# A change to a kernel

A Trainium2 kernel in Tile. Each change is traced through the code before it is run; then its result is given, and at the end why.

## The inputs

From the reference program:

~~~python
D_MODEL = 1024
BATCH = 1
SEQ = 1024
DEPTH = 1
MEM_LEN = 256
HEAD_DIM = 128
ATTN_HEADS = 6
ATTN_KV_HEADS = 2
ATTN_GROUP = ATTN_HEADS // ATTN_KV_HEADS
WINDOW = 128
BLOCK = 128
ROPE_DIM = HEAD_DIM // 4
ROPE_THETA = 500000.0
LRU_WIDTH = 768
LRU_BLOCKS = 6
LRU_BLOCK_W = LRU_WIDTH // LRU_BLOCKS
CONV_WIDTH = 4
CONV_LEFT = CONV_WIDTH // 2
LRU_C = 8.0
MEM_HEADS = 4
N_BRANCH = 3
PEER_HEADS = 8
PEER_KEYS = 128
PEER_EXPERTS = PEER_KEYS * PEER_KEYS
PEER_QDIM = 256
PEER_HALF = PEER_QDIM // 2
PEER_TOPK = 16
PEER_CHUNK = 128
EPS = 1e-6
NEG_INF = -1e30
ATTN_Q_W = ATTN_HEADS * HEAD_DIM
ATTN_KV_W = ATTN_KV_HEADS * HEAD_DIM
MEM_Q_W = MEM_HEADS * HEAD_DIM
GATE_W = N_BRANCH * D_MODEL
IN_W = ATTN_Q_W + 2 * ATTN_KV_W + 2 * LRU_WIDTH + MEM_Q_W + GATE_W
kernel_name = "hybrid_swa_rglru_mem_peer_encoder"
~~~

The reference program's inputs, by name, type and shape:

~~~text
x: float32 [1, 1024, 1024]
mem: float32 [1, 256, 1024]
positions: int32 [1, 1024]
g_mix: float32 [1, 1024]
g_mem: float32 [1, 1024]
w_in: float32 [1, 1024, 6400]
gate_b: float32 [1, 3072]
attn_sink: float32 [1, 6]
conv_w: float32 [1, 4, 768]
conv_b: float32 [1, 768]
lru_wr: float32 [1, 2, 6, 128, 128]
lru_br: float32 [1, 2, 768]
lru_wi: float32 [1, 2, 6, 128, 128]
lru_bi: float32 [1, 2, 768]
lru_lambda: float32 [1, 2, 768]
w_mem_kv: float32 [1, 1024, 1024]
p_attn: float32 [1, 768, 1024]
p_lru: float32 [1, 768, 1024]
p_mem: float32 [1, 512, 1024]
w_out: float32 [1, 1024, 1024]
g_ffn: float32 [1, 1024]
w_peer_q: float32 [1, 1024, 2048]
peer_sub_keys: float32 [1, 8, 2, 128, 128]
peer_u: float32 [1, 16384, 1024]
peer_v: float32 [1, 16384, 1024]
g_final: float32 [1024]
~~~

## The kernel

This version passes the check below. Parts that the changes do not touch are left out, as marked.

~~~python
from contextlib import ExitStack
import numpy as np
import concourse.bass as bass
import concourse.tile as tile
from concourse import mybir
from concourse._compat import with_exitstack
F32 = mybir.dt.float32
F32R = mybir.dt.float32r
BF = mybir.dt.bfloat16
I32 = mybir.dt.int32
U32 = mybir.dt.uint32
AF = mybir.ActivationFunctionType
OP = mybir.AluOpType
AX = mybir.AxisListType
PSUM = bass.MemoryType.PSUM
DRAM = bass.MemoryType.DRAM
T = 1024
D = 1024
DC = D // 128
NT = T // 128
M = 256
HD = 128
SCALE = HD ** -0.5
NEG = -1e30
EPS = 1e-6
NE = 16384
GROUPS = [("d", 3), ("d", 2), ("g", 3)]
HP = 3000
WB = {0: (4, 3), 1: (4, 3), 2: (4, 2)}
NHELD = 4
LO_A, LO_B, LO_U, LO_V = "PV", "P", "P", "P"
UB = 5
RB = 2
SB = 2
GQ = 4
TG = 32
CQ, CK, CV, CX, CL, CM, CG = 0, 6, 8, 10, 16, 22, 26
BOUND = []
LENS = []
# ... lines 40 to 45 left out
NCAND = _p
@with_exitstack
def encoder_layer(ctx, tc, x, mem, pos, g_mix, g_mem, w_in, gate_b, sink, conv_w, conv_b, lru_wr, lru_br,
                  lru_wi, lru_bi, lam, w_mem, p_all, w_out, g_ffn_c, g_ffn_r, w_pq, subk, u_tab, u_t, v_tab,
                  g_final, inv_freq, sgn, bounds, out):
    nc = tc.nc
    tiles = []
    for kind, n in GROUPS:
        tiles += [kind] * n
    assert len(tiles) == NT
    ND = tiles.count("d")
    consts = ctx.enter_context(tc.tile_pool(name="consts", bufs=1, side="right"))
    small = ctx.enter_context(tc.tile_pool(name="small", bufs=4, side="right"))
    pes = ExitStack()
    pmm = pes.enter_context(tc.tile_pool(name="pmm", bufs=4, space=PSUM))
    ptr = pes.enter_context(tc.tile_pool(name="ptr", bufs=2, space=PSUM))
    pss = pes.enter_context(tc.tile_pool(name="pss", bufs=2, space=PSUM))
    dram = ctx.enter_context(tc.tile_pool(name="dram", bufs=1, space=DRAM))
    br_d = dram.tile([16, 128, T], F32, name="br_d")
    xn_d = dram.tile([NT, 128, D], F32, name="xn_d")
    h2_d = dram.tile([NT, 128, D], F32, name="h2_d")
    ht_d = dram.tile([2, 128, DC, T], F32, name="ht_d")
    NTG = ND * 128 // TG
    if ND:
        g_d = dram.tile([NTG, 128, 128, TG], F32, name="g_d")
    def const(name, shape, src, dt=F32, eng=None):
        t = consts.tile(shape, dt, name=name)
        (eng or nc.sync).dma_start(t, src)
        return t
    jp = consts.tile([128, 128], I32, name="jp")
    nc.gpsimd.iota(jp, pattern=[[1, 128]], base=0, channel_multiplier=-1)
    ident = consts.tile([128, 128], F32, name="ident")
    nc.vector.tensor_scalar(ident, jp, 0.0, None, op0=OP.is_equal)
    iota_f = consts.tile([128, 128], F32, name="iota_f")
# ... lines 80 to 83 left out
    rx = consts.tile([128, NT], F32, name="rx")
    def rsqrt(v, n, pool, y=None):
        if y is None:
            y = pool.tile([128, n], F32, name="rs_y")
        t = pool.tile([128, n], F32, name="rs_t")
        nc.vector.tensor_scalar(y.bitcast(I32), v.bitcast(I32), -0.5, 1597463007.0, op0=OP.mult, op1=OP.add)
        for _ in range(3):
            nc.vector.tensor_mul(t, y, y)
            nc.vector.scalar_tensor_tensor(t, t, -0.5, v, op0=OP.mult, op1=OP.mult)
            nc.vector.scalar_tensor_tensor(y, t, 1.5, y, op0=OP.add, op1=OP.mult)
        return y
    def rms(xts, junks, pool=None, to=None):
        pool = pool or small
        n = len(xts)
        v = pool.tile([128, n], F32, name="vv")
        for k in range(n):
            nc.scalar.activation(junks[k], xts[k], AF.Square, accum_out=v[:, k:k + 1])
        nc.vector.tensor_scalar(v, v, 1.0 / D, EPS, op0=OP.mult, op1=OP.add)
        return rsqrt(v, n, pool, to)
    def mm3(ps, terms, first=True, last=True):
        n = len(terms)
        for k, (lh, ll, rh, rl) in enumerate(terms):
            s = first and k == 0
            e = last and k == n - 1
            nc.tensor.matmul(ps, lh, rh, start=s, stop=False)
            nc.tensor.matmul(ps, lh, rl, start=False, stop=False)
            nc.tensor.matmul(ps, ll, rh, start=False, stop=e)
    turn = {}
    wbufs = [2, 2]
    def split(hi, lo, raw, engines):
        nc.scalar.activation(hi, raw, AF.Copy)
        k = turn[engines] = turn.get(engines, -1) + 1
        eng = nc.gpsimd if engines[k % len(engines)] == "P" else nc.vector
        eng.tensor_sub(lo, raw, hi)
    def load_w(pool, src, engines, nc_=DC):
        raw = pool.tile([128, DC, 128], F32, name="w_raw", bufs=wbufs[0])
        nc.sync.dma_start(raw[:, :nc_], src)
        hi = pool.tile([128, DC, 128], F32R, name="w_hi", bufs=wbufs[1])
        lo = pool.tile([128, DC, 128], F32R, name="w_lo", bufs=wbufs[1])
        split(hi[:, :nc_], lo[:, :nc_], raw[:, :nc_], engines)
        return hi, lo
    def load_w256(pool, wide, src0, src1, engines):
        hi = wide.tile([128, DC, 256], F32R, name="wv_hi", bufs=1)
        lo = wide.tile([128, DC, 256], F32R, name="wv_lo", bufs=1)
        for k, src in enumerate((src0, src1)):
            raw = pool.tile([128, DC, 128], F32, name="w_raw", bufs=wbufs[0])
            nc.sync.dma_start(raw, src)
            split(hi[:, :, k * 128:(k + 1) * 128], lo[:, :, k * 128:(k + 1) * 128], raw, engines)
        return hi, lo
    def transposed(xs, gcol, hi, lo):
        n = len(xs)
        for dc in range(DC):
            p = ptr.tile([128, n, 128], F32, name="tr")
            for k in range(n):
                nc.tensor.transpose(p[:, k], xs[k][:, dc * 128:(dc + 1) * 128], ident)
            pv = p.rearrange("p a b -> p (a b)")
            nc.scalar.activation(hi[:, dc], pv, AF.Copy, scale=gcol[:, dc:dc + 1])
            nc.vector.scalar_tensor_tensor(lo[:, dc], pv, gcol[:, dc:dc + 1], hi[:, dc], op0=OP.mult,
                                           op1=OP.subtract)
    def normed(pool, srcs, to=None, have=None):
        n = len(srcs)
        xt = [pool.tile([128, D], F32, name="xin", bufs=n) for _ in srcs]
        xs = [pool.tile([128, D], F32, name="xs", bufs=n) for _ in srcs]
        for k in range(n):
            nc.sync.dma_start(xt[k], srcs[k])
        r = have if have is not None else rms(xt, xs, to=to)
        for k in range(n):
            nc.vector.tensor_scalar(xs[k], xt[k], r[:, k:k + 1], None, op0=OP.mult)
        return xs
    with ExitStack() as pa:
        ah = pa.enter_context(tc.tile_pool(name="ah", bufs=1, side="left"))
        wp = pa.enter_context(tc.tile_pool(name="wpa", bufs=2, side="left"))
        h_hi = ah.tile([128, DC, T], F32R, name="h_hi")
        h_lo = ah.tile([128, DC, T], F32R, name="h_lo")
        with tc.tile_pool(name="xa", bufs=2, side="left", reuse_waits="tile") as xa:
# ... lines 159 to 165 left out
        def proj(src, evac, wide=2):
            hi, lo = load_w(wp, src, LO_A)
            for nh in range(2):
                ps = pmm.tile([128, 512], F32, name="mm")
                sl = slice(nh * 512, (nh + 1) * 512)
                mm3(ps, [(hi[:, dc], lo[:, dc], h_hi[:, dc, sl], h_lo[:, dc, sl]) for dc in range(DC)])
                evac(ps, sl)
        mk = pa.enter_context(tc.tile_pool(name="memkv", bufs=1, side="left", reuse_waits="tile"))
        km = mk.tile([128, 4, M], F32, name="km")
        vm = mk.tile([128, 2, 512], F32, name="vm")
        with tc.tile_pool(name="memx", bufs=1, side="left", reuse_waits="tile") as mp:
            m_hi = mp.tile([128, DC, M], F32R, name="m_hi")
            m_lo = mp.tile([128, DC, M], F32R, name="m_lo")
            xs = normed(mp, [mem[k * 128:(k + 1) * 128] for k in range(2)])
            transposed(xs, gmem, m_hi, m_lo)
            for h in range(4):
                hi, lo = load_w(wp, w_mem[h], LO_A)
                ps = pmm.tile([128, M], F32, name="mm")
                mm3(ps, [(hi[:, dc], lo[:, dc], m_hi[:, dc], m_lo[:, dc]) for dc in range(DC)])
                nc.scalar.activation(km[:, h], ps, AF.Copy)
            for q in range(2):
                hi, lo = load_w256(wp, mp, w_mem[4 + 2 * q], w_mem[5 + 2 * q], LO_A)
                for mb in range(2):
                    ps = pmm.tile([128, 256], F32, name="mm")
# ... lines 190 to 192 left out
        with tc.tile_pool(name="lru", bufs=1, side="left", reuse_waits="tile") as lp, \
                tc.tile_pool(name="lruc", bufs=1, side="left", reuse_waits="tile") as lc:
            wr = lc.tile([128, 2, 6, 128], F32, name="wr")
            nc.sync.dma_start(wr, lru_wr)
            wi = lc.tile([128, 2, 6, 128], F32, name="wi")
            nc.sync.dma_start(wi, lru_wi)
            cw = lc.tile([128, 6, 4], F32, name="cw")
            nc.sync.dma_start(cw, conv_w)
            cb = lc.tile([128, 6], F32, name="cb")
            nc.sync.dma_start(cb, conv_b)
            rb = lc.tile([128, 3, 12], F32, name="rb")
# ... lines 204 to 206 left out
            hb = lc.tile([128, 2, 12], F32, name="hb")
            nc.vector.tensor_scalar(hb, rb[:, 0:2], 0.5, None, op0=OP.mult)
            sp = lc.tile([128, 6, 12], F32, name="sp")
# ... lines 210 to 225 left out
            for b in range(6):
                xp = lp.tile([128, T + 3], F32, name="xp")
# ... lines 228 to 230 left out
                xc = lp.tile([128, T], F32, name="xc", bufs=2)
# ... lines 232 to 234 left out
                gl = lp.tile([128, T], F32, name="gl", bufs=2)
                proj(w_in[CL + b], lambda ps, sl: nc.scalar.activation(gl[:, sl], ps, AF.Gelu_apprx_tanh))
                hs = []
                for d in range(2):
                    c = d * 6 + b
                    tr = lp.tile([128, T], F32, name="l_r", bufs=2)
                    ti = lp.tile([128, T], F32, name="l_i", bufs=2)
                    for wt, dst, k in ((wr, tr, 0), (wi, ti, 1)):
                        for nh in range(2):
                            ps = pss.tile([128, 512], F32, name="ss")
# ... lines 245 to 247 left out
                    th = lp.tile([128, T], F32, name="l_t", bufs=2)
                    nc.scalar.activation(th, tr, AF.Tanh, scale=sp2[:, c:c + 1], bias=sp2[:, c:c + 1])
                    nc.scalar.activation(tr, tr, AF.Exp, scale=sp4n[:, c:c + 1], bias=sp4n[:, c:c + 1])
                    aa = lp.tile([128, T], F32, name="l_a", bufs=2)
# ... lines 252 to 267 left out
        aq = pa.enter_context(tc.tile_pool(name="aq", bufs=1, side="left", reuse_waits="tile"))
        qT = aq.tile([128, 8, T], F32, name="qT")
        vt = aq.tile([128, NT, 256], F32, name="vt")
        with tc.tile_pool(name="rope", bufs=1, side="left", reuse_waits="tile") as rp:
            pi = rp.tile([32, T], I32, name="pi")
            nc.sync.dma_start(pi, pos.to_broadcast([32, T]))
            cosT = rp.tile([32, T], F32, name="cosT")
            sinT = rp.tile([32, T], F32, name="sinT")
            ang = rp.tile([32, T], F32, name="ang")
            fr = rp.tile([32, 2], F32, name="fr")
# ... lines 278 to 281 left out
            n1 = rp.tile([32, T], F32, name="n1")
            n2 = rp.tile([32, T], F32, name="n2")
# ... lines 284 to 307 left out
            for h in (6, 7, 0, 1, 2, 3, 4, 5):
                def ev(ps, sl, h=h):
                    nc.scalar.activation(qT[:, h, sl], ps, AF.Copy)
                proj(w_in[CQ + h], ev)
                rot = rp.tile([32, T], F32, name="rot", bufs=2)
# ... lines 313 to 318 left out
            for t in range(NT):
                ps = pmm.tile([128, 256], F32, name="mm")
# ... lines 321 to 323 left out
        mp = pa.enter_context(tc.tile_pool(name="mema", bufs=1, side="left", reuse_waits="tile"))
        qm = mp.tile([128, 4, T], F32, name="qm")
        for h in range(4):
            proj(w_in[CM + h], lambda ps, sl, h=h: nc.scalar.activation(qm[:, h, sl], ps, AF.Copy))
        with tc.tile_pool(name="att", bufs=2, side="left", reuse_waits="tile") as ap:
            maskb = ap.tile([128, 384], F32, name="maskb", bufs=1)
# ... lines 330 to 332 left out
            snk = ap.tile([128, 6], F32, name="snk", bufs=1)
            nc.sync.dma_start(snk, sink.to_broadcast([128, 6]))
            for n in range(NT):
                b0, b1 = max(0, n - 1), min(NT, n + 2)
                W = (b1 - b0) * 128
                off = (b0 - (n - 1)) * 128
                qs = slice(n * 128, (n + 1) * 128)
                for kv in range(2):
                    sp_ = ap.tile([128, 3, 384], F32, name="sp_")
                    for g in range(3):
                        ps = pss.tile([128, 384], F32, name="ss")
# ... lines 344 to 346 left out
                    st = small.tile([128, 5, 3], F32, name="st")
# ... lines 348 to 360 left out
                    po = pmm.tile([128, 384], F32, name="mm")
                    for s in range(b1 - b0):
                        p = ptr.tile([128, 3, 128], F32, name="tr")
                        for g in range(3):
                            nc.tensor.transpose(p[:, g], sp_[:, g, s * 128:(s + 1) * 128], ident)
                        pt = ap.tile([128, 384], F32, name="pt", bufs=3)
# ... lines 367 to 369 left out
                    ob = ap.tile([128, 3, 128], F32, name="ob")
                    nc.vector.tensor_copy(ob.rearrange("p a b -> p (a b)"), po)
                    nc.sync.dma_start(br_d[kv * 3:kv * 3 + 3, :, qs].rearrange("c p t -> p c t"), ob)
        for n in range(NT):
            qs = slice(n * 128, (n + 1) * 128)
            sm = mp.tile([128, 4, M], F32, name="sm", bufs=2)
            st = small.tile([128, 3, 4], F32, name="stm")
            for hh in range(2):
                ps = pss.tile([128, 2, M], F32, name="ss")
                for k in range(2):
                    nc.tensor.matmul(ps[:, k], qm[:, 2 * hh + k, qs], km[:, 2 * hh + k], start=True, stop=True)
                nc.vector.tensor_reduce(out=st[:, 0, 2 * hh:2 * hh + 2], in_=ps, axis=AX.X, op=OP.max)
                nc.vector.tensor_scalar(st[:, 0, 2 * hh:2 * hh + 2], st[:, 0, 2 * hh:2 * hh + 2], -SCALE, None, op0=OP.mult)
                for k in range(2):
                    h = 2 * hh + k
                    nc.scalar.activation(sm[:, h], ps[:, k], AF.Exp, scale=SCALE, bias=st[:, 0, h:h + 1],
                                         accum_out=st[:, 1, h:h + 1])
            nc.vector.reciprocal(st[:, 2], st[:, 1])
            for h in range(4):
                nc.vector.tensor_scalar(sm[:, h], sm[:, h], st[:, 2, h:h + 1], None, op0=OP.mult)
            po = pmm.tile([128, 4, 128], F32, name="mm")
            pts = []
            for mb in range(2):
                p = ptr.tile([128, 4, 128], F32, name="tr")
                for h in range(4):
                    nc.tensor.transpose(p[:, h], sm[:, h, mb * 128:(mb + 1) * 128], ident)
                pt = mp.tile([128, 4, 128], F32, name="ptm", bufs=4)
# ... lines 397 to 402 left out
            ob = mp.tile([128, 4, 128], F32, name="obm", bufs=2)
            nc.vector.tensor_copy(ob, po)
            nc.sync.dma_start(br_d[12:16, :, qs].rearrange("c p t -> p c t"), ob)
    keep = ctx.enter_context(tc.tile_pool(name="keep", bufs=1, side="right", reuse_waits="tile"))
    mkes = ExitStack()
    mk = mkes.enter_context(tc.tile_pool(name="mk", bufs=1, side="left", reuse_waits="tile"))
    grb = mk.tile([128, D], F32, name="grb")
    nc.sync.dma_start(grb, g_ffn_r.to_broadcast([128, D]))
    gbv = mk.tile([128, 24], F32, name="gbv")
    nc.sync.dma_start(gbv, gate_b)
    nc.vector.tensor_scalar(gbv, gbv, 0.5, None, op0=OP.mult)
    skt = mk.tile([128, 16, 128], F32, name="skt")
    nc.sync.dma_start(skt, subk)
    bndf = mk.tile([128, 48], F32, name="bndf")
    nc.sync.dma_start(bndf, bounds.to_broadcast([128, 48]))
    bnd = mk.tile([128, 3, 16], BF, name="bnd")
    nc.vector.tensor_copy(bnd.rearrange("p a b -> p (a b)"), bndf)
    NR = ND * 128
    h2_hi = keep.tile([128, DC, NR], F32R, name="h2_hi")
    h2_lo = keep.tile([128, DC, NR], F32R, name="h2_lo")
    route = {}
    def top_keys(rt, v1, ix, sc):
        s2 = rt.tile([128, 128], F32, name="s2", bufs=2)
        nc.vector.max(out=v1[:, 0:8], in_=sc)
        nc.vector.max_index(ix[:, 0:8], v1[:, 0:8], sc)
        nc.vector.match_replace(out=s2, in_to_replace=v1[:, 0:8], in_values=sc, imm_value=-3e38)
        nc.vector.max(out=v1[:, 8:16], in_=s2)
        nc.vector.max_index(ix[:, 8:16], v1[:, 8:16], s2)
    def routing(rt, t, v1, ix):
        ixf = rt.tile([128, 8, 2, 16], BF, name="ixf")
        nc.vector.tensor_copy(ixf.rearrange("p a b c -> p (a b) c"), ix)
        vv = v1.rearrange("p (a b) c -> p a b c", b=2)
        cand = rt.tile([128, 8, NCAND], F32, name="cand")
        o = 0
        for a in range(8):
            n = LENS[a]
            nc.vector.tensor_add(cand[:, :, o:o + n], vv[:, :, 0, a:a + 1].to_broadcast([128, 8, n]), vv[:, :, 1, 0:n])
            o += n
        nc.vector.tensor_add(cand[:, :, o:o + 8], vv[:, :, 0, 8:16], vv[:, :, 1, 0:1].to_broadcast([128, 8, 8]))
        bv = rt.tile([128, 8, 16], F32, name="bv")
        bp = rt.tile([128, 8, 16], U32, name="bp")
        for h in range(8):
            c2 = rt.tile([128, NCAND], F32, name="c2", bufs=2)
            nc.vector.max(out=bv[:, h, 0:8], in_=cand[:, h])
            nc.vector.max_index(bp[:, h, 0:8], bv[:, h, 0:8], cand[:, h])
            nc.vector.match_replace(out=c2, in_to_replace=bv[:, h, 0:8], in_values=cand[:, h], imm_value=-3e38)
            nc.vector.max(out=bv[:, h, 8:16], in_=c2)
            nc.vector.max_index(bp[:, h, 8:16], bv[:, h, 8:16], c2)
        bpf = rt.tile([128, 8, 16], BF, name="bpf")
        nc.vector.tensor_copy(bpf, bp)
        ge = rt.tile([128, 8, 16, 15], BF, name="ge")
        nc.vector.tensor_tensor(ge, bpf[:, :, :, None].to_broadcast([128, 8, 16, 15]),
                                bnd[:, 0, 0:15][:, None, None, :].to_broadcast([128, 8, 16, 15]), op=OP.is_ge)
        gx = rt.tile([128, 8, 16, 16], BF, name="gx")
        dif = rt.tile([128, 8, 15], BF, name="dif")
        nc.vector.tensor_sub(dif, ixf[:, :, 0, 1:16], ixf[:, :, 0, 0:15])
        sel = (keep if tiles[t] == "g" else mk).tile([128, 3, 128], F32, name=f"sel{t}")
        fi = sel[:, 0].rearrange("p (a b) -> p a b", a=8)
        fj = sel[:, 1].rearrange("p (a b) -> p a b", a=8)
        gt = sel[:, 2].rearrange("p (a b) -> p a b", a=8)
        gxv = gx[:, :, :, 0:15]
        nc.vector.tensor_mul(gxv, ge, dif[:, :, None, :].to_broadcast([128, 8, 16, 15]))
        nc.vector.tensor_reduce(out=fi, in_=gxv, axis=AX.X, op=OP.add)
        nc.vector.tensor_add(fi, fi, ixf[:, :, 0, 0:1].to_broadcast([128, 8, 16]))
        nc.vector.tensor_mul(gxv, ge, bnd[:, 1, 0:15][:, None, None, :].to_broadcast([128, 8, 16, 15]))
        st = rt.tile([128, 8, 16], F32, name="stt")
        stb = rt.tile([128, 8, 16], BF, name="stb")
        nc.vector.tensor_reduce(out=st, in_=gxv, axis=AX.X, op=OP.add)
        nc.vector.tensor_sub(stb, bpf, st)
        nc.vector.tensor_tensor(gx, stb[:, :, :, None].to_broadcast([128, 8, 16, 16]),
                                bnd[:, 2][:, None, None, :].to_broadcast([128, 8, 16, 16]), op=OP.is_equal)
        nc.vector.tensor_mul(gx, gx, ixf[:, :, 1, :][:, :, None, :].to_broadcast([128, 8, 16, 16]))
        nc.vector.tensor_reduce(out=fj, in_=gx, axis=AX.X, op=OP.add)
        nc.vector.tensor_sub(gt, bv, bv[:, :, 0:1].to_broadcast([128, 8, 16]))
        nc.scalar.activation(sel[:, 2], sel[:, 2], AF.Exp)
        sm = rt.tile([128, 2, 8], F32, name="gsm")
        nc.vector.tensor_reduce(out=sm[:, 0], in_=gt, axis=AX.X, op=OP.add)
        nc.vector.reciprocal(sm[:, 1], sm[:, 0])
        nc.vector.tensor_mul(gt, gt, sm[:, 1][:, :, None].to_broadcast([128, 8, 16]))
        route[t] = sel
    def merge_group(gi, t0, n, kind, r0):
        N = n * 128
        reg = slice(r0 * 128, r0 * 128 + N)
        tok = slice(t0 * 128, t0 * 128 + N)
        wbufs[:] = WB[gi]
        def pool(name, bufs=1):
            return tc.tile_pool(name=name, bufs=bufs, side="left", reuse_waits="tile")
        with pool("wpb", 2) as wq, pool("mgm") as mm_:
            mg = mm_.tile([128, DC, N], F32, name="mg")
            if kind == "d":
                hh, hl = h2_hi[:, :, reg], h2_lo[:, :, reg]
            else:
                hh = mm_.tile([128, DC, N], F32R, name="hh")
                hl = mm_.tile([128, DC, N], F32R, name="hl")
            with tc.high_priority(offset=HP):
                nc.sync.dma_start(hh.bitcast(F32), ht_d[0, :, :, tok])
                nc.sync.dma_start(hl.bitcast(F32), ht_d[1, :, :, tok])
            with pool("mg1") as s1:
                for br, c0, ncx in ((1, 6, 6), (0, 0, 6), (2, 12, 4)):
                    bts = []
                    for c in range(ncx):
                        raw = s1.tile([128, N], F32, name="b_raw", bufs=2)
                        nc.sync.dma_start(raw, br_d[c0 + c, :, tok])
                        bt = s1.tile([128, 2, N], F32R, name="b_hl", bufs=7)
                        split(bt[:, 0], bt[:, 1], raw, "V")
                        bts.append(bt)
                    for f in range(DC):
                        hi, lo = load_w(wq, w_in[CG + br * 8 + f], LO_B)
                        pg = pmm.tile([128, N], F32, name="mm")
                        mm3(pg, [(hi[:, dc], lo[:, dc], hh[:, dc], hl[:, dc]) for dc in range(DC)])
                        sg = s1.tile([128, N], F32, name="sg", bufs=2)
                        nc.scalar.activation(sg, pg, AF.Tanh, scale=0.5, bias=gbv[:, br * 8 + f:br * 8 + f + 1])
                        hi, lo = load_w(wq, p_all[f, :, c0:c0 + ncx], LO_B, ncx)
                        pp = pmm.tile([128, N], F32, name="mm")
                        mm3(pp, [(hi[:, c], lo[:, c], bts[c][:, 0], bts[c][:, 1]) for c in range(ncx)])
                        if br == 1:
                            nc.vector.scalar_tensor_tensor(mg[:, f], sg, 1.0, pp, op0=OP.add, op1=OP.mult)
                        else:
                            nc.vector.scalar_tensor_tensor(sg, sg, 1.0, pp, op0=OP.add, op1=OP.mult)
                            nc.vector.tensor_add(mg[:, f], mg[:, f], sg)
            with pool("mg2") as s2:
                xn = s2.tile([128, n, D], F32, name="xn")
                for k in range(n):
                    nc.sync.dma_start(xn[:, k], x[(t0 + k) * 128:(t0 + k + 1) * 128])
                with pool("mgh") as sh:
                    mh = sh.tile([128, DC, N], F32R, name="mh")
                    ml = sh.tile([128, DC, N], F32R, name="ml")
                    for f in range(DC):
                        nc.scalar.activation(mh[:, f], mg[:, f], AF.Copy, scale=0.5)
                        nc.vector.scalar_tensor_tensor(ml[:, f], mg[:, f], 0.5, mh[:, f], op0=OP.mult, op1=OP.subtract)
                    for f in range(DC):
                        hi, lo = load_w(wq, w_out[f], LO_B)
                        ps = pmm.tile([128, N], F32, name="mm")
                        mm3(ps, [(hi[:, dc], lo[:, dc], mh[:, dc], ml[:, dc]) for dc in range(DC)])
                        ev = sh.tile([128, N], F32, name="ev", bufs=2)
                        nc.scalar.activation(ev, ps, AF.Copy)
                        p = ptr.tile([128, n, 128], F32, name="tr")
# ... lines 540 to 543 left out
                with pool("mgx") as sx:
                    xss = [sx.tile([128, D], F32, name="xs", bufs=n) for k in range(n)]
                    r = rms([xn[:, k] for k in range(n)], xss)
                    for k in range(n):
                        xs = xss[k]
                        nc.vector.tensor_scalar(xs, xn[:, k], r[:, k:k + 1], None, op0=OP.mult)
                        nc.sync.dma_start(xn_d[t0 + k], xn[:, k])
                        if kind == "g":
                            h2 = sx.tile([128, D], F32, name="h2")
                            nc.vector.tensor_mul(h2, xs, grb)
                            nc.sync.dma_start(h2_d[t0 + k], h2)
                    transposed(xss, gffn, hh, hl)
            with tc.tile_pool(name="mg3", bufs=1, side="right", reuse_waits="tile") as s3:
                v1 = [s3.tile([128, 16, 16], F32, name="v1", bufs=n) for k in range(n)]
                ix = [s3.tile([128, 16, 16], U32, name="ix", bufs=n) for k in range(n)]
                for f in range(16):
                    hi, lo = load_w(wq, w_pq[f], LO_B)
                    ps = pmm.tile([128, N], F32, name="mm")
                    mm3(ps, [(hi[:, dc], lo[:, dc], hh[:, dc], hl[:, dc]) for dc in range(DC)])
                    qp = s3.tile([128, N], F32, name="qp", bufs=2)
                    nc.scalar.activation(qp, ps, AF.Copy)
                    p = pss.tile([128, n, 128], F32, name="ss")
                    for k in range(n):
                        nc.tensor.matmul(p[:, k], qp[:, k * 128:(k + 1) * 128], skt[:, f], start=True, stop=True)
                    sc = s3.tile([128, n, 128], F32, name="sc", bufs=3)
                    nc.scalar.activation(sc, p, AF.Copy)
                    for k in range(n):
                        top_keys(s3, v1[k][:, f], ix[k][:, f], sc[:, k])
                for k in range(n):
                    routing(s3, t0 + k, v1[k], ix[k])
    gfr = keep.tile([128, D], F32, name="gfr")
    nc.sync.dma_start(gfr, g_final.to_broadcast([128, D]))
    def finish(pool, t, acc, o):
        r = rms([acc], [o], pool)
        nc.vector.scalar_tensor_tensor(o, acc, r, gfr, op0=OP.mult, op1=OP.mult)
        nc.sync.dma_start(out[t * 128:(t + 1) * 128], o)
    class Gathers:
        def __init__(self, ts):
            self.steps = [(t, ph, q) for t in ts for ph in range(2) for q in range(128)]
            self.issued = self.done = 0
            self.u, self.st = {}, {}
        def issue(self):
            if self.issued == len(self.steps):
                return
            t, ph, q = self.steps[self.issued]
            if t not in self.st:
                sel = route[t]
                idf = gath.tile([128, 128], F32, name="idf", bufs=1)
                nc.vector.scalar_tensor_tensor(idf, sel[:, 0], 128.0, sel[:, 1], op0=OP.mult, op1=OP.add)
                idx = gath.tile([128, 128], I32, name="idx")
                nc.vector.tensor_copy(idx, idf)
                h2 = gath.tile([128, D], F32, name="h2g", bufs=1)
                nc.sync.dma_start(h2, h2_d[t])
                ac = gath.tile([128, 128], F32, name="ac")
                self.st[t] = [idx, h2, ac, None]
            u = gath.tile([128, D], F32, name="u", bufs=UB)
            nc.gpsimd.indirect_dma_start(out=u, out_offset=None, in_=v_tab if ph else u_tab,
                                         in_offset=bass.IndirectOffsetOnAxis(ap=self.st[t][0][:, q:q + 1], axis=0))
            self.u[self.issued] = u
            self.issued += 1
        def op(self):
            if self.done == len(self.steps):
                return
            t, ph, q = self.steps[self.done]
            u = self.u.pop(self.done)
            idx, h2, ac, acc = self.st[t]
            if ph == 0:
                junk = gath.tile([128, D], F32, name="junk", bufs=1)
                nc.vector.tensor_tensor_reduce(out=junk, in0=u, in1=h2, scale=1.0, scalar=0.0, op0=OP.mult,
                                               op1=OP.add, accum_out=ac[:, q:q + 1])
                if q == 0:
                    acc = self.st[t][3] = gath.tile([128, D], F32, name="accg", bufs=1)
                    nc.sync.dma_start(acc, xn_d[t])
                if q == 127:
                    nc.scalar.activation(ac, ac, AF.Gelu_apprx_tanh)
            else:
                if q == 0:
                    nc.vector.tensor_mul(ac, ac, route[t][:, 2])
                nc.vector.scalar_tensor_tensor(acc, u, ac[:, q:q + 1], acc, op0=OP.mult, op1=OP.add)
                if q == 127:
                    finish(gath, t, acc, gath.tile([128, D], F32, name="junk", bufs=1))
            self.done += 1
        def run(self, n):
            for _ in range(n):
                while self.issued < min(len(self.steps), self.done + UB):
                    self.issue()
                self.op()
    def dense_gates(dp, t, d):
        sel = route[t]
        if True:
            selT = dp.tile([128, 3, 128], F32, name="selT")
            p = ptr.tile([128, 3, 128], F32, name="tr")
            for k in range(3):
                nc.tensor.transpose(p[:, k], sel[:, k], ident)
            nc.scalar.activation(selT, p, AF.Copy)
            for g in range(128 // TG):
                gs = dp.tile([128, 128, TG], F32, name="gs", bufs=1)
                for q in range(TG // 4):
                    p = pss.tile([128, 4, 128], F32, name="ss")
                    tt = g * TG + q * 4
                    oj = dp.tile([128, 4, 128], F32, name="oj")
                    nc.vector.tensor_tensor(oj, iota_f[:, None, :].to_broadcast([128, 4, 128]),
                                            selT[:, 1, tt:tt + 4][:, :, None].to_broadcast([128, 4, 128]),
                                            op=OP.is_equal)
                    for r in range(4):
                        oi = dp.tile([128, 128], F32, name="oi", bufs=6)
                        nc.vector.tensor_scalar(oi, iota_f, selT[:, 0, tt + r:tt + r + 1],
                                                selT[:, 2, tt + r:tt + r + 1], op0=OP.is_equal, op1=OP.mult)
                        nc.tensor.matmul(p[:, r], oj[:, r], oi, start=True, stop=True)
                    nc.scalar.activation(gs[:, :, q * 4:q * 4 + 4], p.rearrange("p t i -> p i t"), AF.Copy)
                nc.sync.dma_start(g_d[d * (128 // TG) + g], gs)
    def dense_experts(ga):
        nd = ND * 128
        halves = [(0, nd)] if nd <= 512 else [(0, nd // 2), (nd // 2, nd)]
        outs = [(k, dh) for k in range(ND) for dh in range(2)]
        hold, loose = outs[:NHELD], outs[NHELD:]
        order = []
        for q in range(max(len(hold), len(loose))):
            order += loose[q:q + 1] + hold[q:q + 1]
        parts = [order[:(len(order) + 1) // 2], order[(len(order) + 1) // 2:]]
        with tc.tile_pool(name="de", bufs=2, side="left", reuse_waits="tile") as dp, \
                tc.tile_pool(name="pacc", bufs=1, space=PSUM, reuse_waits="tile") as pacc, \
                tc.tile_pool(name="pde", bufs=2, space=PSUM, reuse_waits="tile") as pde, \
                tc.manual_schedule():
            held = {o: pacc.tile([128, 512], F32, name=f"acc{o[0]}{o[1]}") for o in hold}
            accs = dp.tile([128, ND - NHELD // 2, D], F32, name="accs", bufs=1)
# ... lines 670 to 672 left out
            def load(i):
                if i >= 128:
                    return
                if i % GQ == 0:
                    gqs[i // GQ] = dp.tile([128, NTG, GQ, TG], F32, name="gq")
                    nc.sync.dma_start(gqs[i // GQ], g_d[:, :, i:i + GQ].rearrange("g p i t -> p g i t"))
                ur[i] = dp.tile([128, DC, 128], F32, name="u_raw", bufs=RB)
                nc.sync.dma_start(ur[i], u_t[i])
            def load_v(i):
                if i >= 128:
                    return
                vr[i] = dp.tile([128, D], F32, name="v_raw", bufs=RB)
                nc.sync.dma_start(vr[i], v_tab[i * 128:(i + 1) * 128])
            def split_u(i):
                if i >= 128:
                    return
                uh = dp.tile([128, DC, 128], F32R, name="u_hi")
                ul = dp.tile([128, DC, 128], F32R, name="u_lo")
                split(uh, ul, ur.pop(i), LO_U)
                us[i] = (uh, ul)
            def split_v(i):
                if i >= 128:
                    return
                vh = dp.tile([128, D], F32R, name="v_hi", bufs=3)
                vl = dp.tile([128, D], F32R, name="v_lo", bufs=3)
                split(vh, vl, vr.pop(i), LO_V)
                vs[i] = (vh, vl)
            def up(i, a, b):
                uh, ul = us[i]
                ps = pde.tile([128, b - a], F32, name="pu")
                mm3(ps, [(uh[:, dc], ul[:, dc], h2_hi[:, dc, a:b], h2_lo[:, dc, a:b]) for dc in range(DC)])
                ge = dp.tile([128, b - a], F32, name="ge")
                nc.scalar.activation(ge, ps, AF.Gelu_apprx_tanh)
                return ge
            def gated(i, a, b, ge):
                if a == 0:
                    cs[i] = (dp.tile([128, nd], F32R, name="c_hi", bufs=2 * SB),
                             dp.tile([128, nd], F32R, name="c_lo", bufs=2 * SB))
                ch, cl = cs[i]
                gv = ge.rearrange("p (g t) -> p g t", t=TG)
                nc.vector.tensor_mul(gv, gv, gqs[i // GQ][:, a // TG:b // TG, i % GQ])
                nc.vector.tensor_copy(ch[:, a:b], ge)
                nc.vector.tensor_sub(cl[:, a:b], ge, ch[:, a:b])
            def down(i0, o):
                k, dh = o
                tk = slice(k * 128, (k + 1) * 128)
                ds_ = slice(dh * 512, (dh + 1) * 512)
                ps = held.get(o)
                if ps is None:
                    ps = pde.tile([128, 512], F32, name="pv")
# ... lines 723 to 725 left out
                if o in held:
                    return None
                ev = dp.tile([128, 512], F32, name="ev", bufs=3)
                nc.scalar.activation(ev, ps, AF.Copy)
                return lambda: nc.vector.tensor_add(accs[:, k - NHELD // 2, ds_], ev, accs[:, k - NHELD // 2, ds_])
            for i in range(RB):
                load(i)
            load_v(0)
            split_u(0)
            total = len(ga.steps)
            for i in range(128 + SB):
                pair = (i // SB - 1) * SB
# ... lines 738 to 743 left out
                due = total * (i + 1) // 128 - ga.done if i < 128 else 0
                work = []
                if i < 128:
                    ges = [(a, b, up(i, a, b)) for a, b in halves]
                part = parts[i % SB] if pair >= 0 else []
                fl = [down(pair, o) for o in part]
                fl = [f for f in fl if f]
                if i < 128:
                    work += [lambda a=a, b=b, g=g: gated(i, a, b, g) for a, b, g in ges]
                work += fl
                m = len(work)
                for q, f in enumerate(work):
                    ga.run(due * (q + 1) // (m + 1) - due * q // (m + 1))
                    f()
                ga.run(due - due * m // (m + 1))
            for k in range(ND):
                if k < NHELD // 2:
                    xt = dp.tile([128, D], F32, name="u_raw", bufs=RB)
                    nc.sync.dma_start(xt, xn_d[dense_tiles[k]])
                    for dh in range(2):
                        nc.vector.tensor_add(xt[:, dh * 512:dh * 512 + 512], held[k, dh], xt[:, dh * 512:dh * 512 + 512])
                else:
                    xt = accs[:, k - NHELD // 2]
                finish(dp, dense_tiles[k], xt, dp.tile([128, D], F32, name="v_raw", bufs=RB))
    dense_tiles = [t for t in range(NT) if tiles[t] == "d"]
    t0 = 0
    d0 = 0
    dg = None
    for gi, (kind, n) in enumerate(GROUPS):
        if kind == "g":
            merge_group(gi, t0, n, kind, 0)
        else:
            merge_group(gi, t0, n, kind, d0)
            if dg is None:
                dg = mkes.enter_context(tc.tile_pool(name="dg", bufs=2, side="left", reuse_waits="tile"))
            for k in range(n):
                dense_gates(dg, t0 + k, d0 + k)
            d0 += n
        t0 += n
    gath = ctx.enter_context(tc.tile_pool(name="gath", bufs=2, side="right", reuse_waits="tile"))
    mkes.close()
    pes.close()
    dense_experts(Gathers([t for t in range(NT) if tiles[t] == "g"]))
def layout(inp):
    a = {k: np.asarray(v) for k, v in inp.items()}
    ct = np.ascontiguousarray
    def col(v):
        return ct(v.reshape(-1, 128).T)
    def wch(w, n):
        return ct(w.reshape(-1, 128, w.shape[1] // n, n).transpose(2, 1, 0, 3))
    half = 16
    inv = np.float32(500000.0) ** (-np.arange(0, 32, 2, dtype=np.float32) / np.float32(32))
    bounds = np.zeros((1, 48), np.float32)
    bounds[0, 0:15] = BOUND
    bounds[0, 16:31] = LENS[:15]
    bounds[0, 32:48] = np.arange(16)
    p_all = np.concatenate([a["p_attn"][0], a["p_lru"][0], a["p_mem"][0]], axis=0)
    return {
        "x": ct(a["x"][0]),
        "mem": ct(a["mem"][0]),
        "pos": ct(a["positions"]),
        "g_mix": col(a["g_mix"][0]),
        "g_mem": col(a["g_mem"][0]),
        "w_in": wch(a["w_in"][0], 128),
        "gate_b": col(a["gate_b"][0]),
        "sink": ct(a["attn_sink"]),
        "conv_w": ct(a["conv_w"][0].reshape(4, 6, 128).transpose(2, 1, 0)),
        "conv_b": col(a["conv_b"][0]),
        "lru_wr": ct(a["lru_wr"][0].transpose(2, 0, 1, 3)),
        "lru_br": col(a["lru_br"][0].reshape(-1)),
        "lru_wi": ct(a["lru_wi"][0].transpose(2, 0, 1, 3)),
        "lru_bi": col(a["lru_bi"][0].reshape(-1)),
        "lam": col(a["lru_lambda"][0].reshape(-1)),
        "w_mem": wch(a["w_mem_kv"][0], 128),
        "p_all": wch(p_all, 128),
        "w_out": wch(a["w_out"][0], 128),
        "g_ffn_c": col(a["g_ffn"][0]),
        "g_ffn_r": ct(a["g_ffn"]),
        "w_pq": wch(a["w_peer_q"][0], 128),
        "subk": ct(a["peer_sub_keys"][0].transpose(3, 0, 1, 2).reshape(128, 16, 128)),
        "u_tab": ct(a["peer_u"][0]),
        "u_t": ct(a["peer_u"][0].reshape(128, 128, 8, 128).transpose(0, 3, 2, 1)),
        "v_tab": ct(a["peer_v"][0]),
        "g_final": ct(a["g_final"][None]),
        "inv_freq": ct(np.concatenate([inv, inv])[:, None].astype(np.float32)),
        "sgn": ct(np.repeat(np.array([-1, 1], np.float32), half)[:, None]),
        "bounds": bounds,
    }
_OUTS = [((T, D), "float32")]
def kernel(**inputs):
# ... lines 834 to 838 left out
    for name, a in layout(inputs).items():
        arrays[f"in_{name}_dram"] = a
        args.append(nc.dram_tensor(f"in_{name}_dram", a.shape, mybir.dt.from_np(a.dtype), kind="ExternalInput").ap())
    for i, (shape, dtype) in enumerate(_OUTS):
        args.append(nc.dram_tensor(f"out_{i}_dram", shape, mybir.dt.from_np(np.dtype(dtype)), kind="ExternalOutput").ap())
# ... lines 844 to 848 left out
~~~

## The check

Each version is built for the chip and then run in the instruction-level simulator with its race detector on. The run must end, and the outputs must be finite and agree with the reference within bounds. A version can fail by a data race, a semaphore race, a deadlock, NaN or inf, wrong values, a read of memory that it has not written, or a refusal by the build. The simulator fills memory that was never written with NaN and refuses most reads of bytes that still belong to an earlier tile. Tile gives a tile its slot at its first write; tiles of one tag take their slots in the order in which the code first writes them, while other ready work may be reordered; a deadlock over slots is found when the kernel is built. The race detector takes semaphore waits and drains, with what follows from them, as order. Queue order serves between TensorE's matmuls and transposes, except in the row-tile case below; on another engine it does not order a compute instruction's write after an earlier compute instruction's read, whatever the distance. It also counts as data races, when nothing orders them, two engines on one PSUM bank and 32-partition quadrant, reads included; two matmuls from different row tiles of one tiling mode into one bank and quadrant; and two Pool instructions in which different Q7 cores both read or both write the same 16 partitions, the cores being counted from each operand's start partition. A wait on an engine's compute instruction covers its earlier compute instructions. Most reads of SBUF or PSUM bytes last written under another tensor's name are refused, padding included.

## Change 1, to the kernel above

~~~diff
--- before.py
+++ after.py
@@ -25,11 +25,15 @@
 EPS = 1e-6
 NE = 16384
 GROUPS = [("d", 3), ("d", 2), ("g", 3)]
+ORDER = [("m", 0), ("m", 1), ("G", 0), ("G", 1), ("m", 2)]
 HP = 3000
+RH = 2
+RBUD = 7.0
+G0 = 5
 WB = {0: (4, 3), 1: (4, 3), 2: (4, 2)}
 NHELD = 4
 LO_A, LO_B, LO_U, LO_V = "PV", "P", "P", "P"
-UB = 5
+UB = 4
 RB = 2
 SB = 2
 GQ = 4
@@ -415,7 +419,7 @@
     nc.sync.dma_start(skt, subk)
     bndf = mk.tile([128, 48], F32, name="bndf")
     nc.sync.dma_start(bndf, bounds.to_broadcast([128, 48]))
-    bnd = mk.tile([128, 3, 16], BF, name="bnd")
+    bnd = keep.tile([128, 3, 16], BF, name="bnd")
     nc.vector.tensor_copy(bnd.rearrange("p a b -> p (a b)"), bndf)
     NR = ND * 128
     h2_hi = keep.tile([128, DC, NR], F32R, name="h2_hi")
@@ -431,54 +435,81 @@
     def routing(rt, t, v1, ix):
         ixf = rt.tile([128, 8, 2, 16], BF, name="ixf")
         nc.vector.tensor_copy(ixf.rearrange("p a b c -> p (a b) c"), ix)
+        yield 0.25
         vv = v1.rearrange("p (a b) c -> p a b c", b=2)
         cand = rt.tile([128, 8, NCAND], F32, name="cand")
         o = 0
         for a in range(8):
             n = LENS[a]
             nc.vector.tensor_add(cand[:, :, o:o + n], vv[:, :, 0, a:a + 1].to_broadcast([128, 8, n]), vv[:, :, 1, 0:n])
+            yield 0.25
             o += n
         nc.vector.tensor_add(cand[:, :, o:o + 8], vv[:, :, 0, 8:16], vv[:, :, 1, 0:1].to_broadcast([128, 8, 8]))
+        yield 0.25
         bv = rt.tile([128, 8, 16], F32, name="bv")
         bp = rt.tile([128, 8, 16], U32, name="bp")
         for h in range(8):
             c2 = rt.tile([128, NCAND], F32, name="c2", bufs=2)
             nc.vector.max(out=bv[:, h, 0:8], in_=cand[:, h])
+            yield 0.25
             nc.vector.max_index(bp[:, h, 0:8], bv[:, h, 0:8], cand[:, h])
+            yield 0.25
             nc.vector.match_replace(out=c2, in_to_replace=bv[:, h, 0:8], in_values=cand[:, h], imm_value=-3e38)
+            yield 0.25
             nc.vector.max(out=bv[:, h, 8:16], in_=c2)
+            yield 0.25
             nc.vector.max_index(bp[:, h, 8:16], bv[:, h, 8:16], c2)
+            yield 0.25
         bpf = rt.tile([128, 8, 16], BF, name="bpf")
         nc.vector.tensor_copy(bpf, bp)
-        ge = rt.tile([128, 8, 16, 15], BF, name="ge")
-        nc.vector.tensor_tensor(ge, bpf[:, :, :, None].to_broadcast([128, 8, 16, 15]),
-                                bnd[:, 0, 0:15][:, None, None, :].to_broadcast([128, 8, 16, 15]), op=OP.is_ge)
-        gx = rt.tile([128, 8, 16, 16], BF, name="gx")
+        yield 0.25
         dif = rt.tile([128, 8, 15], BF, name="dif")
         nc.vector.tensor_sub(dif, ixf[:, :, 0, 1:16], ixf[:, :, 0, 0:15])
+        yield 0.25
         sel = (keep if tiles[t] == "g" else mk).tile([128, 3, 128], F32, name=f"sel{t}")
         fi = sel[:, 0].rearrange("p (a b) -> p a b", a=8)
         fj = sel[:, 1].rearrange("p (a b) -> p a b", a=8)
         gt = sel[:, 2].rearrange("p (a b) -> p a b", a=8)
-        gxv = gx[:, :, :, 0:15]
-        nc.vector.tensor_mul(gxv, ge, dif[:, :, None, :].to_broadcast([128, 8, 16, 15]))
-        nc.vector.tensor_reduce(out=fi, in_=gxv, axis=AX.X, op=OP.add)
-        nc.vector.tensor_add(fi, fi, ixf[:, :, 0, 0:1].to_broadcast([128, 8, 16]))
-        nc.vector.tensor_mul(gxv, ge, bnd[:, 1, 0:15][:, None, None, :].to_broadcast([128, 8, 16, 15]))
         st = rt.tile([128, 8, 16], F32, name="stt")
         stb = rt.tile([128, 8, 16], BF, name="stb")
-        nc.vector.tensor_reduce(out=st, in_=gxv, axis=AX.X, op=OP.add)
-        nc.vector.tensor_sub(stb, bpf, st)
-        nc.vector.tensor_tensor(gx, stb[:, :, :, None].to_broadcast([128, 8, 16, 16]),
-                                bnd[:, 2][:, None, None, :].to_broadcast([128, 8, 16, 16]), op=OP.is_equal)
-        nc.vector.tensor_mul(gx, gx, ixf[:, :, 1, :][:, :, None, :].to_broadcast([128, 8, 16, 16]))
-        nc.vector.tensor_reduce(out=fj, in_=gx, axis=AX.X, op=OP.add)
+        for h0 in range(0, 8, RH):
+            hs = slice(h0, h0 + RH)
+            ge = rt.tile([128, RH, 16, 15], BF, name="ge")
+            nc.vector.tensor_tensor(ge, bpf[:, hs, :, None].to_broadcast([128, RH, 16, 15]),
+                                    bnd[:, 0, 0:15][:, None, None, :].to_broadcast([128, RH, 16, 15]), op=OP.is_ge)
+            yield RH / 4
+            gx = rt.tile([128, RH, 16, 16], BF, name="gx")
+            gxv = gx[:, :, :, 0:15]
+            nc.vector.tensor_mul(gxv, ge, dif[:, hs, None, :].to_broadcast([128, RH, 16, 15]))
+            yield RH / 4
+            nc.vector.tensor_reduce(out=fi[:, hs], in_=gxv, axis=AX.X, op=OP.add)
+            yield RH / 4
+            nc.vector.tensor_mul(gxv, ge, bnd[:, 1, 0:15][:, None, None, :].to_broadcast([128, RH, 16, 15]))
+            yield RH / 4
+            nc.vector.tensor_reduce(out=st[:, hs], in_=gxv, axis=AX.X, op=OP.add)
+            yield RH / 4
+            nc.vector.tensor_sub(stb[:, hs], bpf[:, hs], st[:, hs])
+            yield 0.25
+            nc.vector.tensor_tensor(gx, stb[:, hs, :, None].to_broadcast([128, RH, 16, 16]),
+                                    bnd[:, 2][:, None, None, :].to_broadcast([128, RH, 16, 16]), op=OP.is_equal)
+            yield RH / 4
+            nc.vector.tensor_mul(gx, gx, ixf[:, hs, 1, :][:, :, None, :].to_broadcast([128, RH, 16, 16]))
+            yield RH / 4
+            nc.vector.tensor_reduce(out=fj[:, hs], in_=gx, axis=AX.X, op=OP.add)
+            yield RH / 4
+        nc.vector.tensor_add(fi, fi, ixf[:, :, 0, 0:1].to_broadcast([128, 8, 16]))
+        yield 0.25
         nc.vector.tensor_sub(gt, bv, bv[:, :, 0:1].to_broadcast([128, 8, 16]))
+        yield 0.25
         nc.scalar.activation(sel[:, 2], sel[:, 2], AF.Exp)
+        yield 0.25
         sm = rt.tile([128, 2, 8], F32, name="gsm")
         nc.vector.tensor_reduce(out=sm[:, 0], in_=gt, axis=AX.X, op=OP.add)
+        yield 0.25
         nc.vector.reciprocal(sm[:, 1], sm[:, 0])
+        yield 0.25
         nc.vector.tensor_mul(gt, gt, sm[:, 1][:, :, None].to_broadcast([128, 8, 16]))
+        yield 0.25
         route[t] = sel
     def merge_group(gi, t0, n, kind, r0):
         N = n * 128
@@ -553,9 +584,12 @@
                             nc.vector.tensor_mul(h2, xs, grb)
                             nc.sync.dma_start(h2_d[t0 + k], h2)
                     transposed(xss, gffn, hh, hl)
-            with tc.tile_pool(name="mg3", bufs=1, side="right", reuse_waits="tile") as s3:
-                v1 = [s3.tile([128, 16, 16], F32, name="v1", bufs=n) for k in range(n)]
-                ix = [s3.tile([128, 16, 16], U32, name="ix", bufs=n) for k in range(n)]
+            with ExitStack() as rs:
+                rt = (ctx if gi == len(GROUPS) - 1 else rs).enter_context(
+                    tc.tile_pool(name="rt", bufs=1, side="right", reuse_waits="tile"))
+                s3 = rs.enter_context(tc.tile_pool(name="mg3", bufs=1, side="right", reuse_waits="tile"))
+                v1 = [rt.tile([128, 16, 16], F32, name="v1", bufs=n) for k in range(n)]
+                ix = [rt.tile([128, 16, 16], U32, name="ix", bufs=n) for k in range(n)]
                 for f in range(16):
                     hi, lo = load_w(wq, w_pq[f], LO_B)
                     ps = pmm.tile([128, N], F32, name="mm")
@@ -569,8 +603,11 @@
                     nc.scalar.activation(sc, p, AF.Copy)
                     for k in range(n):
                         top_keys(s3, v1[k][:, f], ix[k][:, f], sc[:, k])
+                if gi == len(GROUPS) - 1:
+                    return [routing(rt, t0 + k, v1[k], ix[k]) for k in range(n)]
                 for k in range(n):
-                    routing(s3, t0 + k, v1[k], ix[k])
+                    for _ in routing(rt, t0 + k, v1[k], ix[k]):
+                        pass
     gfr = keep.tile([128, D], F32, name="gfr")
     nc.sync.dma_start(gfr, g_final.to_broadcast([128, D]))
     def finish(pool, t, acc, o):
@@ -608,8 +645,7 @@
             u = self.u.pop(self.done)
             idx, h2, ac, acc = self.st[t]
             if ph == 0:
-                junk = gath.tile([128, D], F32, name="junk", bufs=1)
-                nc.vector.tensor_tensor_reduce(out=junk, in0=u, in1=h2, scale=1.0, scalar=0.0, op0=OP.mult,
+                nc.vector.tensor_tensor_reduce(out=u, in0=u, in1=h2, scale=1.0, scalar=0.0, op0=OP.mult,
                                                op1=OP.add, accum_out=ac[:, q:q + 1])
                 if q == 0:
                     acc = self.st[t][3] = gath.tile([128, D], F32, name="accg", bufs=1)
@@ -621,7 +657,7 @@
                     nc.vector.tensor_mul(ac, ac, route[t][:, 2])
                 nc.vector.scalar_tensor_tensor(acc, u, ac[:, q:q + 1], acc, op0=OP.mult, op1=OP.add)
                 if q == 127:
-                    finish(gath, t, acc, gath.tile([128, D], F32, name="junk", bufs=1))
+                    finish(gath, t, acc, h2)
             self.done += 1
         def run(self, n):
             for _ in range(n):
@@ -652,7 +688,7 @@
                         nc.tensor.matmul(p[:, r], oj[:, r], oi, start=True, stop=True)
                     nc.scalar.activation(gs[:, :, q * 4:q * 4 + 4], p.rearrange("p t i -> p i t"), AF.Copy)
                 nc.sync.dma_start(g_d[d * (128 // TG) + g], gs)
-    def dense_experts(ga):
+    def dense_experts(ga, late):
         nd = ND * 128
         halves = [(0, nd)] if nd <= 512 else [(0, nd // 2), (nd // 2, nd)]
         outs = [(k, dh) for k in range(ND) for dh in range(2)]
@@ -733,6 +769,13 @@
             load_v(0)
             split_u(0)
             total = len(ga.steps)
+            def route_some(budget):
+                while budget > 0 and late:
+                    cost = next(late[0], None)
+                    if cost is None:
+                        late.pop(0)
+                    else:
+                        budget -= cost
             for i in range(128 + SB):
                 pair = (i // SB - 1) * SB
                 if i:
@@ -741,7 +784,7 @@
                     split_u(i + 1)
                 load(i + RB)
                 load_v(i + 1)
-                due = total * (i + 1) // 128 - ga.done if i < 128 else 0
+                due = max(0, total * (i + 1 - G0) // (128 - G0) - ga.done) if i < 128 else 0
                 work = []
                 if i < 128:
                     ges = [(a, b, up(i, a, b)) for a, b in halves]
@@ -753,6 +796,7 @@
                 work += fl
                 m = len(work)
                 for q, f in enumerate(work):
+                    route_some(RBUD / m)
                     ga.run(due * (q + 1) // (m + 1) - due * q // (m + 1))
                     f()
                 ga.run(due - due * m // (m + 1))
@@ -766,24 +810,22 @@
                     xt = accs[:, k - NHELD // 2]
                 finish(dp, dense_tiles[k], xt, dp.tile([128, D], F32, name="v_raw", bufs=RB))
     dense_tiles = [t for t in range(NT) if tiles[t] == "d"]
-    t0 = 0
-    d0 = 0
+    starts = [sum(n for _, n in GROUPS[:gi]) for gi in range(len(GROUPS))]
+    dstart = [sum(n for kind, n in GROUPS[:gi] if kind == "d") for gi in range(len(GROUPS))]
     dg = None
-    for gi, (kind, n) in enumerate(GROUPS):
-        if kind == "g":
-            merge_group(gi, t0, n, kind, 0)
-        else:
-            merge_group(gi, t0, n, kind, d0)
+    for what, gi in ORDER:
+        kind, n = GROUPS[gi]
+        if what == "m":
+            late = merge_group(gi, starts[gi], n, kind, dstart[gi])
             if dg is None:
                 dg = mkes.enter_context(tc.tile_pool(name="dg", bufs=2, side="left", reuse_waits="tile"))
+        else:
             for k in range(n):
-                dense_gates(dg, t0 + k, d0 + k)
-            d0 += n
-        t0 += n
+                dense_gates(dg, starts[gi] + k, dstart[gi] + k)
     gath = ctx.enter_context(tc.tile_pool(name="gath", bufs=2, side="right", reuse_waits="tile"))
     mkes.close()
     pes.close()
-    dense_experts(Gathers([t for t in range(NT) if tiles[t] == "g"]))
+    dense_experts(Gathers([t for t in range(NT) if tiles[t] == "g"]), late)
 def layout(inp):
     a = {k: np.asarray(v) for k, v in inp.items()}
     ct = np.ascontiguousarray
~~~

### Trace

1. Hunks in order.
 - Constants: `ORDER`, `RH = 2`, `RBUD = 7.0`, `G0 = 5` are new; `UB` goes 5 to 4.
 - `bnd` moves from pool `mk` to `keep`.
 - `routing` becomes a generator; `ge` and `gx` become slices of two heads; `fi`, `st`, `stb`, `fj` are written per slice, and the `fi` base add moves after the loop.
 - `merge_group`: a new pool `rt` (right side) holds `v1`, `ix` and routing's tiles. For the last group it lives in `ctx`, and generators are returned.
 - `Gathers.op`: the `junk` tile goes; the product is written over `u`; `finish` takes `h2` as its output tile.
 - `dense_experts(ga, late)`: `route_some` advances routing; `due` starts after `G0` trips.
 - Driver: order m0, m1, G0, G1, m2, with `starts` = [0,3,5] and `dstart` = [0,3,5].

2. Is `bnd` alive when routing runs late? `mkes.close()` ends `mk` before `dense_experts`. `bnd` is now in `keep`, written by `tensor_copy` from `bndf` early. The late generators take `sel` from `keep`, since tiles 5 to 7 are "g". `v1` and `ix` are in `rt`, in `ctx`. Nothing late reads `mk`.

3. Does the sliced arithmetic give the old values? For h0 = 0, 2, 4, 6, `ge` compares `bpf[:, hs]` with the bounds. `ge` times `dif`, written to `gxv`, reduces to `fi[:, hs]`; `ge` times row 1 of `bnd`, written to `gxv`, reduces to `st[:, hs]`. Then full `gx` (16 columns) is rewritten by `is_equal`, multiplied and reduced to `fj[:, hs]`. All 8 heads are covered. `fi` gets its base once, afterwards. Each column of `gx` is written before being read. The values are the same.

4. Is `route[5]` set before the first gather? Cost of one generator: 0.25 for `ixf`, 8 adds, 1 add, 40 in the head loop, `bpf`, `dif` = 52 yields = 13.0. Four slices at 8 × 0.5 + 0.25 = 17.0. The tail has 6 yields = 1.5. Total 31.5. Each trip spends at least 7.0 (`route_some(RBUD / m)`, m times, each call running until its budget is gone). Trips 0 to 4 spend at least 35, so the call after the last yield sets `route[5]` and pops it. `due` at i = 4 is 768·0//123 = 0, and at i = 5 it is 768·1//123 = 6. The lookup is safe. Tile 6 finishes near trip 9 and tile 7 near trip 13, while their gathers start near trips 45 and 86. At i = 127, 768·123//123 = 768, so all steps run.

5. Driver: `dense_gates` for tiles 0 to 4 follow m0 and m1, so `route` holds them and `sel` is in the open `mk`. For m2, `r0` = 5 affects only `reg`, which the printed "g" branch does not use (part of merge_group is left out). `late` is the value from m2, the last entry.

6. Space in the dense phase, with 32-byte padding.
 - Left (`de`): accs 12288, gq 20480, u_raw 8192, v_raw 8192, u_hi/lo 16384, v_hi/lo 24576, ge 2560, c_hi/lo 20480, ev 6144, rms scraps 192: 119488.
 - Keep: 40960 + 4096 + 4608 + 96 = 49760.
 - `rt`, if NCAND is 50 (its lines are left out): 6144 + ixf 512 + cand 1600 + bv/bp 1024 + c2 448 + bpf 256 + dif 256 + stt 512 + stb 256 + ge 960 + gx 1024 + gsm 64 = 13056.
 - `gath`: 512 + 1024 + 4096 + 1024 + 16384 + 4096 + 192 = 27328.
 - Consts and small come to about 2560, some lines being left out.
 - The sum is 212192 against 212992 (the roughly 208 KiB that the Trainium skill's SBUF page gives as usable). It fits narrowly on these figures; the unseen consts lines keep this from being proof.

7. `tensor_tensor_reduce(out=u, in0=u, in1=h2, ...)`: the output covers exactly the first input, same element order, fp32 SBUF. Partial overlap is the hazard that the Trainium skill's VectorE page describes for 2-port modes; here the overlap is exact, and two tensor inputs have no 2-port mode. Reuse of `u`: step k is issued when `issued < done + 4`, so op k−4 has been traced and slot k mod 4 can be released. This closes.

8. `finish(gath, t, acc, h2)`: when is `h2` last used, and when does its one slot get a new tenant? `h2g` has `bufs=1`. The tile is taken in `issue` at the first step of a tile of tokens: `h2 = gath.tile([128, D], F32, name="h2g", bufs=1)` followed by `nc.sync.dma_start(h2, h2_d[t])`, its first write.
 - Token tile 5 has steps 0 to 255; step 256 is (6, 0, 0).
 - First trips: done = 0, issues 0 to 3; step 0 writes h2g for tile 5. No conflict.
 - Middle: at done = 127 the last phase-0 op reads `h2`. In the former code that was the final access, and issue of step 256 came over 100 ops later.
 - At done = 253, `run` issues while `issued < min(768, 257)`, so step 256 is issued. `6 not in self.st`, so the DMA into the new h2g is emitted here. Ops 253, 254 and 255 are still to come.
 - Op 255 (ph 1, q 127) calls `finish` with tile 5's `h2`: a Square activation writes it, a vector op writes it, and `nc.sync.dma_start(out[...], o)` reads it.

9. Could the slot be freed sooner? A tile's release depends on all its accessors, and those of op 255 belong to the old tile object. The new DMA needs that release. The sync queue carries the new h2g DMA, and the out DMA, an accessor the release needs, is emitted after it on the same queue. The block is under `tc.manual_schedule()`, whose emitted order puts the h2g DMA first; it waits for a release that follows the store behind it. Could ready work be reordered to escape? Even with freedom, the `scalar_tensor_tensor` of each phase-1 op needs only `u`, `ac` and `acc`, but the pinned order keeps the DMA first. This is a cycle, and no count of other slots relieves it.

10. Remaining tags. `accg` (bufs 1): its new tile is written in op 256, after `finish` of op 255, so it is clean. `idf` (bufs 1) is read only by the conversion beside it. `idx` and `ac` have two slots; tile 7's come after tile 5 is done. Routing's one-slot tags run one generator at a time, in order. Only `h2g` crosses.

11. Weighing: the routing budget, pool lifetimes and values hold; space is tight but fits as far as the lines show. The crossing on `h2g` occurs at step 256 on every schedule, with tile 6's load needing the slot that tile 5's `finish` still has to use. The forecast is a slot deadlock, reported when the kernel is built.

Verdict before the run: it deadlocks (chance of passing: 4 in 100).

### Result

The version deadlocked.

~~~text
DeadlockException: Deadlock detected!
Tile h2g_22446 (needed by I-22447, InstDMACopy from kernel.py::633) is waiting for a slot of tag 'h2g' (without tag= or offset=, a tile's tag is its name) of pool 'gath' (bufs=1); all of that tag's slots are held by h2g_16286.
Tile u_22601 (needed by I-22604, InstDMACopy from kernel.py::637) is waiting for a slot of tag 'u' (without tag= or offset=, a tile's tag is its name) of pool 'gath' (bufs=4); all of that tag's slots are held by u_22449, u_22455, u_22460, u_22589.
Tile pv_22728 (needed by I-22729, InstMatmult from kernel.py::112) is waiting for a slot of tag 'pv' (without tag= or offset=, a tile's tag is its name) of pool 'pde' (bufs=2); all of that tag's slots are held by pv_22704, pv_22719.
If the tiles on a line above must be live at the same time, raise bufs= for their tag or give some of them another tag.
  line 886, in kernel: with _tile.TileContext(nc, schedule_with_timeline_sim=True) as tc:
~~~

## Trying a fix

Steps 8 and 9 found this fault: `h2g_22446`, loaded by I-22447, waits for the one `h2g` slot, held by `h2g_16286` until `finish(gath, t, acc, h2)`. The `u` and `pv` lines are likely consequences. `finish` needs an output outside `h2g`; the spent `u` adds no space.

~~~diff
--- before.py
+++ after.py
@@ -658,5 +658,5 @@
                 nc.vector.scalar_tensor_tensor(acc, u, ac[:, q:q + 1], acc, op0=OP.mult, op1=OP.add)
                 if q == 127:
-                    finish(gath, t, acc, h2)
+                    finish(gath, t, acc, u)
             self.done += 1
         def run(self, n):
~~~

The last use of each `h2` becomes q 127 of phase 0, traced long before the next load. The `u` of step 255 is read into `acc` before `finish` overwrites it, and a `u` slot is next wanted by step 259, issued after op 255 is traced. That gather may now have to wait for the output store, which no longer stands behind a blocked load. Space is unchanged at about 212192 bytes; its narrow margin and faults hidden after step 256 are the remaining risks. Chance of passing: 88 in 100.

The patched version passed the check.

The pass confirms that `finish` can write its result over the spent `u` and that the one `h2g` slot then suffices; the patched version was not run on a chip. The patch cures the fault for the check and keeps the change whole. At the end of each token tile, one `u` slot is held until the output store has read it.

## Why change 1 failed

The deciding rule is that a slot passes to the next tile of its tag only after every access to the old tile, traced later ones included. It comes from the tile framework, and the message's held slot bears it out. Before the change a separate `junk` tile took the output of `finish`, so the last reader of `h2` was the op with `q` = 127 in phase 0, far ahead of the next load.

On a chip. The build stops while the instructions are being ordered, so no program exists and nothing reaches a chip.

The trace in hindsight. No step needs correcting for the verdict; steps 8 and 9 decided it. The last clause of step 9, that no count of other slots relieves the cycle, is too strong: `UB` is also the lookahead in `run`, and with `UB` = 1 step 256 would be issued only after op 255 is traced, so the load would follow the store.

The routing sums (13.0 + 17.0 + 1.5 = 31.5 against 35 in five trips) and the byte total of 212192 recount correctly. The total rested on left-out lines for `NCAND` and the consts. The pass of the patched version, which takes no more space, settles that the tiles fit and that the late routing, the `bnd` move and the in-place product over `u` pass the check. That the printed order is kept under `tc.manual_schedule()` was an assumption; the message fits it, though it names the held tile and not the store.

To carry over. When a change reuses a one-slot tile as scratch at the end of an item's work, compare the step of that new last use with the step at which the lookahead first writes the next item's tile of that tag, and check which queue holds both.
